# A change to a kernel

A Trainium2 kernel in raw Bass. Each change is traced through the code before it is run; then its result is given, and at the end why.

## The inputs

From the reference program:

~~~python
D_MODEL = 1024
BATCH = 1
SEQ = 256
DEPTH = 2
GRID_W = 64
CTX_LEN = 256
HEAD_DIM = 64
HA = 4
DA = HEAD_DIM
HB = 8
KVB = 2
GB = HB // KVB
DH = HEAD_DIM
WINDOW = 128
BLOCK = 128
ROPE_BASE = 10000.0
N_EXPERTS = 16
N_GROUPS = 4
EXPERTS_PER_GROUP = N_EXPERTS // N_GROUPS
TOP_K = 2
D_EXPERT = 512
MOE_CHUNK = 128
EPS = 1e-6
NEG = -1e30
D_QA = HA * 2 * DA
D_VA = HA * 2 * DA
D_QB = HB * DH
D_KB = KVB * DH
D_IN = 2 * D_QA + D_VA + D_QB + 2 * D_KB
D_MIX_OUT = HA * 2 * DA + HB * DH
SPLITS = (D_QA, 2 * D_QA, 2 * D_QA + D_VA, 2 * D_QA + D_VA + D_QB, 2 * D_QA + D_VA + D_QB + D_KB)
kernel_name = "hybrid_diffattn_swa_moe_dit_block"
_drawn_inputs = setup_inputs
def setup_inputs(seed: int = 0) -> dict:
    key = jax.random.key(seed)
    ks = jax.random.split(key, 20)
    def nrm(k, shape, s):
        return jax.random.normal(k, shape, jnp.float32) * s
    return {
        "x": nrm(ks[0], (BATCH, SEQ, D_MODEL), 1.0),
        "c": nrm(ks[1], (BATCH, D_MODEL), 1.0),
        "ctx": nrm(ks[2], (BATCH, CTX_LEN, D_MODEL), 1.0),
        "c_ctx": nrm(ks[3], (D_MODEL,), 1.0),
        "w_ada": nrm(ks[4], (DEPTH, D_MODEL, 6 * D_MODEL), 0.5 * D_MODEL ** -0.5),
        "b_ada": nrm(ks[5], (DEPTH, 6 * D_MODEL), 0.02),
        "norm_attn": 1.0 + nrm(ks[6], (DEPTH, D_MODEL), 0.05),
        "norm_ffn": 1.0 + nrm(ks[7], (DEPTH, D_MODEL), 0.05),
        "w_in": nrm(ks[8], (DEPTH, D_MODEL, D_IN), D_MODEL ** -0.5),
        "w_out": nrm(ks[9], (DEPTH, D_MIX_OUT, D_MODEL), D_MIX_OUT ** -0.5),
        "lambda_qk": nrm(ks[10], (DEPTH, 4, DA), 0.1),
        "subln": 1.0 + nrm(ks[11], (DEPTH, 2 * DA), 0.05),
        "sink": nrm(ks[12], (DEPTH, HB), 0.5),
        "w_router": nrm(ks[13], (D_MODEL, N_EXPERTS), D_MODEL ** -0.5),
        "b_router": nrm(ks[14], (N_EXPERTS,), 0.01),
        "w1": nrm(ks[15], (DEPTH, N_EXPERTS, D_MODEL, D_EXPERT), D_MODEL ** -0.5),
        "w3": nrm(ks[16], (DEPTH, N_EXPERTS, D_MODEL, D_EXPERT), D_MODEL ** -0.5),
        "w2": nrm(ks[17], (DEPTH, N_EXPERTS, D_EXPERT, D_MODEL), D_EXPERT ** -0.5),
        "norm_final": 1.0 + nrm(ks[18], (D_MODEL,), 0.05),
    }
def setup_inputs(seed=0):
    import zlib
    import numpy as np
    out = dict(_drawn_inputs(seed))
    spreads = {}
    factors = {'lambda_qk': 3.661, 'sink': 24.006, 'subln': 2.9}
    for name, (base, spread) in spreads.items():
        noise = np.random.default_rng([zlib.crc32(name.encode()), seed]).standard_normal(out[name].shape)
        drawn = base * np.exp(spread * noise) if base else spread * noise
        out[name] = __import__('jax').numpy.asarray(drawn.astype(out[name].dtype))
    for name, factor in factors.items():
        out[name] = (out[name] * factor).astype(out[name].dtype)
    return out
~~~

## The kernel

This version passes the check below. Parts that the changes do not touch are left out, as marked.

~~~python
import math
from contextlib import ExitStack
import numpy as np
import concourse.bass as bass
from concourse import mybir
P = 128
DM, SEQ, CTX, DEPTH = 1024, 256, 256, 2
GRID_W = 64
HA, HB, KVB, DH = 4, 8, 2, 64
NE, NG, EPG, TOPK, DE = 16, 4, 4, 2, 512
EPS, NEG = 1e-6, -1e30
ROPE_BASE = 10000.0
KC = DM // P
TT = (SEQ + CTX) // P
LT = SEQ // P
TOK = SEQ + CTX
D_IN = 2304
N_ADA = 6 * DM // 512
TILE = 64
MAXT = TOK // TILE
MAXW = TOK // P
SLOTCOLS = 4096
SCALE = DH ** -0.5
C_ID, C_TRI, C_MB, C_ROPE = 0, 128, 256, 512
C_DEC, C_DECG, C_EB, C_TOK, C_H, C_THR = 768, 784, 788, 804, 808, 809
C_BEF = C_THR + MAXW
C_ALL = C_BEF + NE * NE
# ... lines 28 to 54 left out
    def __init__(self, eng, sem):
        self.eng, self.sem, self.n = eng, sem, 0
    def step(self, ins):
        ins.then_inc(self.sem, 1)
        self.n += 1
        self.eng.wait_ge(self.sem, self.n)
def build(nc, a):
    f32, bf16, i32 = mybir.dt.float32, mybir.dt.bfloat16, mybir.dt.int32
    ALU, ACT, AX = mybir.AluOpType, mybir.ActivationFunctionType, mybir.AxisListType
    ds = bass.ds
    mod_d = nc.dram_tensor("mod_d", [DEPTH, 2, 6 * DM], f32).ap()
    h_d = [nc.dram_tensor(f"h_d{l}", [TOK, DM], f32).ap() for l in range(DEPTH)]
    list_d = [nc.dram_tensor(f"list_d{l}", [NE * TOK, 1], f32).ap() for l in range(DEPTH)]
    y_d = [nc.dram_tensor(f"y_d{l}", [TOPK * P * (TT if l == 0 else LT) + TOK, DM], f32).ap() for l in range(DEPTH)]
    qtiles = [list(range(TT)), list(range(LT))]
    UNITS = ["ka", "va", "kvb", "qa", "qb"]
    UCOL = {"qa": (0, 512), "ka": (512, 512), "va": (1024, 512), "qb": (1536, 512), "kvb": (2048, 256)}
    PROJ = [(l, u, t) for l in range(DEPTH) for u in UNITS
            for t in (range(TT) if u in ("ka", "va", "kvb") else qtiles[l])]
    by_dve = lambda u, t: t < LT and u != "va"
    POST = {True: [s for s in PROJ if by_dve(s[1], s[2])], False: [s for s in PROJ if not by_dve(s[1], s[2])]}
    TR = [s for s in PROJ if s[1] != "va"]
    ATT = [(l, qt, kind, j) for l in range(DEPTH) for qt in qtiles[l] for kind in ("diff", "gqa") for j in (0, 1)]
    WOUT = [(l, t, n) for l in range(DEPTH) for t in qtiles[l] for n in (0, 1)]
    ADA = [(l, n) for l in range(DEPTH) for n in range(N_ADA)]
    first_ada = 4
    heads_in = {"diff": 2, "gqa": 4}
    att0 = [n for n, u in enumerate(ATT) if u[0] == 0]
    rest = list(range(first_ada, len(ADA)))
    ada_at = {n: [] for n in range(len(ATT))}
    for i, x in enumerate(rest):
        ada_at[att0[i * len(att0) // len(rest)]].append(x)
    TU = ["c"]
    for l in range(DEPTH):
        TU += [("mod", l)] + [("hT", l, k) for k in range(KC)]
        TU += [("tr",) + s for s in TR if s[0] == l]
        units = [n for n, u in enumerate(ATT) if u[0] == l]
        for i, n in enumerate(units):
            TU += [("att", n, c) for c in range(heads_in[ATT[n][2]])]
            if i % 4 == 0 and i:
                TU += [("mix", l, ATT[n][1] - 1, h) for h in (0, 1)]
        TU += [("mix", l, qtiles[l][-1], h) for h in (0, 1)]
        TU += [("rt", l, t, h) for t in qtiles[l] for h in (0, 1)]
        TU += [("list", l)]
    tix = {key: i for i, key in enumerate(TU)}
    RS, col = {}, 0
    rs_order = []
    for l in range(DEPTH):
        evs = [("attn", l, TT, DM)] + [("sub", l, qt, HA, 128) for qt in qtiles[l]] + \
              [("ffn", l, t, 1, DM) for t in qtiles[l]]
        if l == DEPTH - 1:
            evs += [("fin", LT, DM)]
        for e in evs:
            RS[e[:-2]] = (col, e[-2], e[-1], len(rs_order))
            rs_order.append(e[:-2])
            col += e[-2]
    n_rs = col
    with ExitStack() as ctx:
        def sb(name, shape, dt=f32):
            return ctx.enter_context(nc.sbuf_tensor(name, shape, dt))
        def sem(name):
            return ctx.enter_context(nc.semaphore(name))
        ring = sb("ring", [P, 6, SLOTCOLS])
        X = sb("X", [P, TT, DM])
        hT = sb("hT", [P, KC, TOK])
        R2 = sb("R2", [P, 9728])
        R3 = sb("R3", [P, 5120])
        modrow = sb("modrow", [P, DEPTH * N_ADA, 128])
        cst = sb("cst", [P, C_ALL])
        wr = sb("wr", [P, KC, NE])
# ... lines 125 to 171 left out
        PT = R3[:, 2048:4096].rearrange("p (b k q) -> p b k q", b=4, k=4)
# ... lines 173 to 191 left out
        S = ctx.enter_context(nc.psum_tensor("S", [P, 4, 512], f32))
        T = [ctx.enter_context(nc.psum_tensor(f"T{i}", [P, 512], f32)) for i in range(2)]
        O = ctx.enter_context(nc.psum_tensor("O", [P, 512], f32))
        AUX = ctx.enter_context(nc.psum_tensor("AUX", [P, 512], f32))
        mc_view = mc[:, :].rearrange("p (i x q) -> p x q i", i=2, x=first_ada)
        def mod_view(bank):
            return bank[:, :].rearrange("p (x q r) -> p x q r", x=first_ada, q=4)[:, :, :, 0:2]
        ut_bank = [S[:, 2, :], AUX]
        slot_full = [sem(f"slot_full{i}") for i in range(6)]
        names = """consts_in x_in small_in router_in bias_in clear_done bank_clear zero_list list_zeroed c_ready
            ada_done ada_out mod_stored1 mod_stored2 coeff_ready proj_done post_dve post_act t_full t_free_act
            t_free_dve act_ssq dve_ssq rstd_ready xn_ready scores_done negm_ready exps_done norm_done
            pv_done places_ready o_out mix_ready wout_done wout_out ga_in ab_in gf_in nfin_in ab_ready h_ready h_stored0 h_stored1
# ... lines 205 to 212 left out
        def load(key, slot, src):
            count[slot] += 16
            loads.append((key, slot, src, last.get(slot)))
            where[key] = (slot, count[slot])
        def cols(w, c0, n):
            return w[:, c0:c0 + n].rearrange("(k p) n -> p k n", p=P)
        def load_ada(x, slot):
            l, n = ADA[x]
            load(("ada", x), slot, cols(a["w_ada"][l], 512 * n, 512))
            last[slot] = (s["ada_done"], x + 1)
        def load_in(l, u, slot):
            load(("in", l, u), slot, cols(a["w_in"][l], *UCOL[u]))
            t_last = max(i for i, st in enumerate(PROJ) if st[:2] == (l, u))
            last[slot] = (s["proj_done"], t_last + 1)
        def load_out(l, n, slot):
            load(("out", l, n), slot, cols(a["w_out"][l], 512 * n, 512))
            last[slot] = (s["wout_done"], 1 + max(i for i, st in enumerate(WOUT) if st[0] == l))
        def expert_src(l, e, part):
            w = a[("w1", "w3", "w2")[part]]
            if isinstance(e, int):
                one = w[l, e]
            else:
                one = w[l, ds(e, 1)].rearrange("a k n -> (a k) n")
            return one.rearrange("(k p) n -> p k n", p=P)
        def load_expert(l, e, part):
            load(("e", l, e, part), 3 * (e % 2) + part, expert_src(l, e, part))
        for x in range(first_ada):
            load_ada(x, x)
        for u, slot in zip(UNITS, (4, 5, 0, 1, 2)):
            load_in(0, u, slot)
        for i, x in enumerate(rest):
            load_ada(x, 3 + i % 3)
            if i == 2:
                for part in range(3):
                    load_expert(0, 0, part)
        for n in (0, 1):
            load_out(0, n, 3 + (len(rest) + n) % 3)
        loads.append("rows0")
        for part in range(3):
            load_expert(0, 1, part)
        loads.append("experts0")
        for i in range(6):
            count[i] += 16 * (NE // 2 - 1)
            last[i] = None
        for u, slot in zip(UNITS, (0, 1, 2, 3, 4)):
            load_in(1, u, slot)
        load_out(1, 0, 5)
        for part in range(3):
            load_expert(1, 0, part)
        load_out(1, 1, 4)
        load_expert(1, 1, 0)
        loads.append("rows1")
        for part in (1, 2):
            load_expert(1, 1, part)
        loads.append("experts1")
        def slot_view(slot, k):
            return ring[:, slot, :].rearrange("p (k n) -> p k n", k=k)
        block = ctx.enter_context(nc.Block())
        @block.sync
        def _(sp):
            def rows(l):
                streams = (0, 1) if l == 0 else (0,)
                sp.wait_ge(s["mod_stored1" if l == 0 else "mod_stored2"], 16 * 4)
                n_att = 1 + max(n for n, u in enumerate(ATT) if u[0] == l)
                sp.wait_ge(s["pv_done"], n_att)
                for i in streams:
# ... lines 279 to 288 left out
            for item in loads:
                if item in ("rows0", "rows1"):
                    rows(int(item[-1]))
                elif item in ("experts0", "experts1"):
# ... lines 293 to 295 left out
                    with sp.Fori(1, NE // 2) as pair:
                        for half in range(2):
                            n = sp.value_load(ntile[0:1, l, ds(2 * pair + (half - 2), 1)], min_val=1, max_val=MAXW)
                            sp.reg_add(n_items, n_items, n)
                            for part, used in enumerate(("up1_done", "up3_done", "down_done")):
                                slot = 3 * half + part
                                sp.wait_ge(s["slots_ready"], l + 1)
# ... lines 303 to 316 left out
                else:
                    key, slot, src, free = item
                    if len(flying) >= 2:
                        sp.wait_ge(*flying[-2])
                    flying.append((slot_full[slot], where[key][1]))
                    if free is not None:
                        sp.wait_ge(*free)
                    k, n = src.shape[1], src.shape[2]
# ... lines 325 to 333 left out
        def _(pool):
# ... lines 335 to 344 left out
            def rsqrt(key):
                c0, w, n, i = RS[key]
                self_.step(pool.tensor_scalar(rstd[:, c0:c0 + w], ssq[:, c0:c0 + w], 1.0 / n, EPS, ALU.mult, ALU.add))
                pool.tensor_tensor(rstd[:, c0:c0 + w], rstd[:, c0:c0 + w], mhalf[:, 0:w], ALU.pow).then_inc(s["rstd_ready"], 1)
            def store_mod(l, n0, n1, stored):
                pool.wait_ge(s["ada_out"], l * N_ADA + n1)
                for q in range(4):
                    dst = mod_d[l].rearrange("i (n q c) -> q i n c", q=4, c=128)[q, :, n0:n1, :]
                    pool.dma_start(dst, modrow[32 * q:32 * q + 2, l * N_ADA + n0:l * N_ADA + n1, :]).then_inc(s[stored], 16)
            n_items = pool.alloc_register("pool_items")
            pool.reg_mov(n_items, 0)
            have, stored, n_gathers, n_more = (pool.alloc_register(f"pool_{n}") for n in ("have", "stored", "gathers", "more"))
            pool.reg_mov(n_gathers, 0)
            pool.reg_mov(n_more, 0)
            tiles = pool.alloc_register("pool_tiles")
            wide = pool.alloc_register("pool_wide")
            n_ssq = 0
            for l in range(DEPTH):
                n_ssq += TT
                pool.wait_ge(s["act_ssq"], n_ssq)
                rsqrt(("attn", l))
                for i, qt in enumerate(qtiles[l]):
                    pool.wait_ge(s["dve_ssq"], 1 + i + (0 if l == 0 else len(qtiles[0])))
                    rsqrt(("sub", l, qt))
                if l == 0:
                    store_mod(0, first_ada, N_ADA, "mod_stored1")
                    store_mod(1, first_ada, N_ADA, "mod_stored2")
                for t in qtiles[l]:
                    n_ssq += 1
                    pool.wait_ge(s["act_ssq"], n_ssq)
                    rsqrt(("ffn", l, t))
                pool.wait_ge(s["list_zeroed"], 16 * DEPTH)
                pool.wait_ge(s["places_ready"], l + 1)
                base = 32 * (0 if l == 0 else len(qtiles[0]))
                for t in qtiles[l]:
                    for k in range(2):
                        pool.indirect_dma_start(
                            out=list_d[l], out_offset=bass.IndirectOffsetOnAxis(ap=slot_ix[:, l, k, t:t + 1], axis=0),
                            in_=cst[:, C_TOK + t:C_TOK + t + 1], in_offset=None).then_inc(s["list_scattered"], 16)
                pool.wait_ge(s["list_scattered"], base + 32 * len(qtiles[l]))
                for h in range(2):
                    pool.dma_start(lst[:, h, :], list_d[l].rearrange("(p c) o -> p (c o)", p=P)).then_inc(s["list_in"], 16)
                pool.wait_ge(s["gix_ready"], l + 1)
                for b in range(2):
                    pool.wait_ge(s[f"h_stored{b}"], 8 * (len(qtiles[0]) + (len(qtiles[1]) if l else 0)))
                rows_of_h = h_d[l][0:P * len(qtiles[l]), :].rearrange("t (h d) -> (t h) d", h=2)
                def gather(column, buf, free, count):
                    pool.reg_add(n_gathers, n_gathers, 1)
                    pool.wait_ge(s["gix_ready"], l + 1)
                    pool.wait_ge(s[free], count)
                    pool.tensor_copy(ix_next[:, buf:buf + 1], g_ix[:, column]).then_inc(s["ix_ready"], 1)
                    pool.wait_ge(s["gix_ready"], l + 1)
                    pool.wait_ge(s["ix_ready"], n_gathers)
                    pool.indirect_dma_start(
                        out=xg[:, buf, :], out_offset=None, in_=rows_of_h,
                        in_offset=bass.IndirectOffsetOnAxis(ap=ix_next[:, buf:buf + 1], axis=0)
                    ).then_inc(s[("first_gathered0", "first_gathered1", "more_gathered")[buf]], 16)
                def gather_more(column):
                    gather(column, 2, "more_flipped", n_more)
                    pool.reg_add(n_more, n_more, 1)
                def load_wide(e):
                    pool.wait_ge(s["gix_ready"], l + 1)
                    pool.reg_mov(wide, pool.value_load(nwide[0:1, l, e], min_val=0, max_val=MAXW))
# ... lines 408 to 430 left out
                for t in qtiles[l]:
                    for k in range(2):
                        pool.indirect_dma_start(
                            out=yk[t][:, k, :], out_offset=None, in_=y_d[l][0:TOPK * P * len(qtiles[l]), :],
                            in_offset=bass.IndirectOffsetOnAxis(ap=row_ix[:, l, k, t:t + 1], axis=0)
                        ).then_inc(s[f"y_gathered{t}"], 16)
# ... lines 437 to 440 left out
        def _(act):
# ... lines 442 to 456 left out
            def full(key):
                act.wait_ge(s["t_full"], tix[key] + 1)
                return T[0]
            def mine(key):
                return tix[key] % 2 == 0
            def copy(out, in_):
                return act.activation(out, in_, ACT.Copy)
# ... lines 464 to 468 left out
            def square_sum(t, key, c):
                c0 = RS[key][0]
                if squares[0]:
                    act.wait_ge(s["act_ssq"], squares[0])
                squares[0] += 1
                act.activation(junk, X[:, t, :], ACT.Square, accum_out=ssq[:, c0 + c:c0 + c + 1]).then_inc(s["act_ssq"], 1)
# ... lines 475 to 480 left out
            for l in range(DEPTH):
# ... lines 482 to 502 left out
                def post(i):
# ... lines 504 to 511 left out
                    if j >= 2:
                        act.wait_ge(s["t_full"], tix[("tr",) + TR[j - 2]] + 1)
                    if u == "kvb":
                        src = S[:, i % 4, 0:128].rearrange("p (v o d) -> p v o d", v=2, o=1).to_broadcast([P, 2, 2, 64])
# ... lines 516 to 519 left out
                def take(key, dst, src_cols, c):
                    full(key)
                    src = T[0][:, 0:src_cols].rearrange("p (c t) -> p c t", c=c)
                    copy(dst, src).then_inc(s["t_free_act"], 1)
                idx = [i for i, st in enumerate(PROJ) if st[0] == l]
                for i in idx + [None]:
                    if i is not None:
                        post(i)
                    prev = (i - 1) if i is not None else idx[-1]
                    if prev >= idx[0] and PROJ[prev][1] != "va" and mine(("tr",) + PROJ[prev]):
                        _, u, t = PROJ[prev]
                        dst = {"ka": kaT, "qa": qaT, "qb": qbT, "kvb": kbT}[u]
                        c = 2 if u == "kvb" else 4
                        take(("tr",) + PROJ[prev], dst[:, :, t * P:(t + 1) * P], c * P, c)
                units = [n for n, u in enumerate(ATT) if u[0] == l]
                for i, n in enumerate(units):
                    _, qt, kind, j = ATT[n]
                    k0 = 0 if qt < LT else SEQ
                    act.wait_ge(s["negm_ready"], n + 1)
                    if i:
                        act.wait_ge(s["t_full"], tix[("att", n - 1, heads_in[ATT[n - 1][2]] - 1)] + 1)
                    else:
                        act.wait_ge(s["t_full"], max(tix[("tr",) + st] for st in TR if st[0] == l) + 1)
                    if kind == "gqa":
                        act.activation(sexp[:, n % 2, :], sdif[:, :], ACT.Exp)
                    for b in range(4):
                        ins = act.activation(Pm[:, b, 0:TOK - k0], S[:, b, 0:TOK - k0], ACT.Exp, bias=negm[:, b:b + 1],
                                             scale=SCALE, accum_out=sums[:, n % 2, b:b + 1])
                    ins.then_inc(s["exps_done"], 1)
                    nk = (TOK - k0) // P
                    for c in range(heads_in[kind]):
                        if mine(("att", n, c)):
                            take(("att", n, c), PT[:, c, 0:nk, :], nk * P, nk)
                    done = [qt - 1] if i % 4 == 0 and i else []
                    if i == len(units) - 1:
                        done.append(qt)
                    for q in done:
                        for h in (0, 1):
                            if mine(("mix", l, q, h)):
                                take(("mix", l, q, h), hT[:, 4 * h:4 * h + 4, q * P:(q + 1) * P], 512, 4)
                base = 0 if l == 0 else len(qtiles[0])
                w0 = WOUT.index((l, 0, 0))
                for i, t in enumerate(qtiles[l]):
                    act.wait_ge(s["wout_out"], w0 + 2 * i + 2)
                    square_sum(t, ("ffn", l, t), 0)
                    act.wait_ge(s["h_ready"], base + i + 1)
                    act.dma_start(h_d[l][t * P:(t + 1) * P, :], hb[:, i % 2, :]).then_inc(s[f"h_stored{i % 2}"], 16)
                    for h in (0, 1):
                        if mine(("rt", l, t, h)):
                            take(("rt", l, t, h), hTs[:, 4 * h:4 * h + 4, :], 512, 4)
                nt = len(qtiles[l])
                act.wait_ge(s["logits_done"], base + nt)
                act.activation(junk[:, 0:nt * NE], AUX[:, 0:nt * NE], ACT.Tanh, scale=0.5).then_inc(s["sig_done"], 1)
                if mine(("list", l)):
                    full(("list", l))
                    act.activation(g_ix[:, P:P + MAXT], T[0][:, 0:MAXT], ACT.Identity, bias=cst[:, C_H:C_H + 1], scale=2.0)
                    act.activation(g_ix[:, 0:P], T[0][:, 0:P], ACT.Identity, bias=cst[:, C_H:C_H + 1],
                                   scale=2.0).then_inc(s["t_free_act"], 1)
                firsts = (NE + 1) * l
                def take_tokens(buf, part, bank, flipped, count, ready):
                    act.wait_ge(s["slots_ready"], l + 1)
                    act.wait_ge(s[flipped], count)
                    copy(xT[:, buf, :, :, 64 * part:64 * part + 64],
                         bank[:, :].rearrange("p (j h t) -> p j h t", j=4, h=2)).then_inc(s[ready], 1)
                def take_more(buf, part):
                    act.reg_add(n_more, n_more, 1)
                    take_tokens(buf, part, T[1], "more_flipped", n_more, "more_ready")
                def load_wide(e):
                    act.reg_mov(wide, act.value_load(nwide[0:1, l, e], min_val=0, max_val=MAXW))
                def item(half, row, is_wide, pair, first):
# ... lines 590 to 602 left out
                    act.wait_ge(s["down_done"], down)
                    if not first:
                        act.wait_ge(s["y_stored"], before)
                    if is_wide:
# ... lines 607 to 648 left out
        def _(dve):
            ch = Chain(dve, s["dve_self"])
            def full(key):
                dve.wait_ge(s["t_full"], tix[key] + 1)
                return T[1]
            def mine(key):
                return tix[key] % 2 == 1
            def bc(ap, shape):
                return ap.to_broadcast(shape)
# ... lines 658 to 663 left out
            dve.tensor_scalar(cs[:, :, :], cth[:, :].rearrange("p (i k) -> p k i", i=2), 0.5, None, ALU.mult).then_inc(s["c_ready"], 1)
            def ada_out(x):
                dve.wait_ge(s["ada_done"], x + 1)
                dve.tensor_tensor(modrow[:, x, :], modrow[:, x, :], AUX[:, 0:128], ALU.add).then_inc(s["ada_out"], 1)
            dve.wait_ge(s["bias_in"], 16 * 4)
            for x in range(2):
# ... lines 670 to 673 left out
            for l in range(DEPTH):
# ... lines 675 to 683 left out
                if mine(("mod", l)):
                    full(("mod", l))
                    dve.tensor_copy(mc_view, mod_view(T[1])).then_inc(s["t_free_dve"], 1)
                dve.wait_ge(t_free[tix[("mod", l)] % 2], tix[("mod", l)] // 2 + 1)
                for i in range(2):
                    ins = dve.scalar_tensor_tensor(Ac[:, i, :], mc[:, 16 * i + 8:16 * i + 16], 1.0, ng[:, KC * l:KC * l + KC], ALU.add, ALU.mult)
# ... lines 690 to 698 left out
                if l == 0:
# ... lines 700 to 708 left out
                    for m in range(DEPTH):
                        lam_init = 0.8 - 0.6 * math.exp(-0.3 * m)
                        ch.step(dve.tensor_tensor(nlam[:, m:m + 1], lexp[:, 2 * m + 1:2 * m + 2], lexp[:, 2 * m:2 * m + 1], ALU.subtract))
                        ch.step(dve.tensor_scalar(nlam[:, m:m + 1], nlam[:, m:m + 1], -lam_init, None, ALU.add))
                def rope(src, heads, t, outs):
                    n = heads * 64
                    v = lambda ap: ap[:, 0:n].rearrange("p (h x b f) -> p h x b f", h=heads, x=2, b=2)
# ... lines 716 to 720 left out
                    for b in range(2):
                        ins = dve.tensor_tensor(v(rope_t2)[:, :, :, b, :], v(src)[:, :, :, 1 - b, :],
                                                bc(sinv[:, :, :, b, :], [P, heads, 2, 16]), ALU.mult)
                    ch.step(ins)
                    for out in outs:
                        ins = dve.tensor_tensor(out, rope_t1[:, 0:n].rearrange("p (h d) -> p h d", h=heads),
                                                rope_t2[:, 0:n].rearrange("p (h d) -> p h d", h=heads), ALU.add)
                    return ins
                def post(i):
                    _, u, t = PROJ[i]
                    if not by_dve(u, t):
                        return
                    dve.wait_ge(s["proj_done"], i + 1)
                    j = TR.index(PROJ[i])
                    if j >= 2:
                        dve.wait_ge(s["t_full"], tix[("tr",) + TR[j - 2]] + 1)
                    src = S[:, i % 4, :]
                    if u == "kvb":
# ... lines 739 to 744 left out
                def take(key, dst, src_cols, c):
                    full(key)
                    dve.tensor_copy(dst, T[1][:, 0:src_cols].rearrange("p (c t) -> p c t", c=c)).then_inc(s["t_free_dve"], 1)
                idx = [i for i, st in enumerate(PROJ) if st[0] == l]
                for i in idx + [None]:
                    if i is not None:
                        post(i)
                    prev = (i - 1) if i is not None else idx[-1]
                    if prev >= idx[0] and PROJ[prev][1] != "va" and mine(("tr",) + PROJ[prev]):
                        _, u, t = PROJ[prev]
                        dst = {"ka": kaT, "qa": qaT, "qb": qbT, "kvb": kbT}[u]
                        c = 2 if u == "kvb" else 4
                        take(("tr",) + PROJ[prev], dst[:, :, t * P:(t + 1) * P], c * P, c)
                units = [n for n, u in enumerate(ATT) if u[0] == l]
                def row_max(n):
                    _, qt, kind, j = ATT[n]
                    k0 = 0 if qt < LT else SEQ
                    dve.wait_ge(s["scores_done"], n + 1)
                    ch.step(dve.tensor_reduce(rm[:, :], S[:, :, 0:TOK - k0], AX.X, ALU.max))
                    if kind == "diff":
                        dve.tensor_scalar(negm[:, :], rm[:, :], -SCALE, None, ALU.mult).then_inc(s["negm_ready"], 1)
                    else:
                        ch.step(dve.scalar_tensor_tensor(negm[:, :], rm[:, :], -SCALE, nsink[:, l, 4 * j:4 * j + 4], ALU.mult, ALU.min))
                        dve.tensor_tensor(sdif[:, :], negm[:, :], sinkb[:, l, 4 * j:4 * j + 4], ALU.add).then_inc(s["negm_ready"], 1)
                row_max(units[0])
                for i, n in enumerate(units):
                    _, qt, kind, j = ATT[n]
                    nkey = TOK if qt < LT else CTX
                    dve.wait_ge(s["exps_done"], n + 1)
                    sm, rc = sums[:, n % 2, :], rec[:, n % 2, :]
                    if kind == "gqa":
                        ch.step(dve.tensor_tensor(sm, sm, sexp[:, n % 2, :], ALU.add))
                    ch.step(dve.reciprocal(rc, sm))
                    if kind == "diff":
                        ch.step(dve.tensor_scalar(rec[:, n % 2, 1::2], rec[:, n % 2, 1::2], nlam[:, l:l + 1], None, ALU.mult))
                        for h in range(2):
                            ch.step(dve.tensor_scalar(Pm[:, 2 * h, 0:nkey], Pm[:, 2 * h, 0:nkey], rc[:, 2 * h:2 * h + 1], None, ALU.mult))
                            dve.scalar_tensor_tensor(Pm[:, 2 * h, 0:nkey], Pm[:, 2 * h + 1, 0:nkey], rc[:, 2 * h + 1:2 * h + 2],
                                                     Pm[:, 2 * h, 0:nkey], ALU.mult, ALU.add).then_inc(s["norm_done"], 1)
                    if i + 1 < len(units):
                        row_max(n + 1)
                    nk = nkey // P
                    for x in ada_at[n]:
                        ada_out(x)
                    for c in range(heads_in[kind]):
                        if mine(("att", n, c)):
                            take(("att", n, c), PT[:, c, 0:nk, :], nk * P, nk)
                    dve.wait_ge(s["pv_done"], n + 1)
                    if kind == "diff":
                        if j == 0 and i:
                            dve.wait_ge(s["t_full"], tix[("mix", l, qt - 1, 1)] + 1)
                        dve.tensor_copy(mix[:, 256 * j:256 * j + 256], O[:, 0:256]).then_inc(s["o_out"], 1)
                        if j == 1:
                            dve.wait_ge(s["o_out"], n + 1)
                            ch.step(dve.tensor_tensor(tmp[:, :], mix[:, 0:512], mix[:, 0:512], ALU.mult))
                            c0 = RS[("sub", l, qt)][0]
                            dve.tensor_reduce(ssq[:, c0:c0 + HA], tmp[:, :].rearrange("p (h d) -> p h d", h=HA), AX.X,
                                              ALU.add).then_inc(s["dve_ssq"], 1)
                    else:
                        dve.tensor_tensor(mix[:, 512 + 256 * j:768 + 256 * j].rearrange("p (h d) -> p h d", h=4),
                                          O[:, 0:256].rearrange("p (h d) -> p h d", h=4),
                                          bc(rc.rearrange("p (h o) -> p h o", o=1), [P, 4, 64]), ALU.mult).then_inc(s["o_out"], 1)
                        if j == 1:
                            c0, _, _, ev = RS[("sub", l, qt)]
                            dve.wait_ge(s["rstd_ready"], ev + 1)
                            mv = mix[:, 0:512].rearrange("p (h d) -> p h d", h=HA)
                            ch.step(dve.tensor_tensor(mv, mv, bc(rstd[:, c0:c0 + HA].rearrange("p (h o) -> p h o", o=1), [P, HA, 128]), ALU.mult))
                            dve.tensor_tensor(mv, mv, bc(subb[:, l, :].rearrange("p (o d) -> p o d", o=1), [P, HA, 128]),
                                              ALU.mult).then_inc(s["mix_ready"], 1)
                    done = [qt - 1] if i % 4 == 0 and i else []
                    if i == len(units) - 1:
                        done.append(qt)
                    for q in done:
                        for h in (0, 1):
                            if mine(("mix", l, q, h)):
                                take(("mix", l, q, h), hT[:, 4 * h:4 * h + 4, q * P:(q + 1) * P], 512, 4)
                streams = 2 if l == 0 else 1
                dve.wait_ge(s["ga_in"], 32 if l == 0 else 48)
                w0 = WOUT.index((l, 0, 0))
                def residual(t):
                    for n in range(2):
                        w = WOUT.index((l, t, n))
                        if w:
                            dve.wait_ge(s["wout_out"], w)
                        dve.wait_ge(s["wout_done"], w + 1)
                        ch.step(dve.tensor_tensor(tmp[:, :], S[:, w % 4, :], gA[:, t // LT, n * 512:(n + 1) * 512], ALU.mult))
                        xs = X[:, t, n * 512:(n + 1) * 512]
                        dve.tensor_tensor(xs, xs, tmp[:, :], ALU.add).then_inc(s["wout_out"], 1)
                def ffn_input(i, t):
                    c0, _, _, ev = RS[("ffn", l, t)]
                    dve.wait_ge(s["rstd_ready"], ev + 1)
                    if i >= 2:
                        dve.wait_ge(s[f"h_stored{i % 2}"], 16 * (base // 2 + i // 2))
                        dve.wait_ge(s["t_full"], tix[("rt", l, t - 2, 1)] + 1)
                    ch.step(dve.scalar_tensor_tensor(hb[:, i % 2, :], X[:, t, :], rstd[:, c0:c0 + 1], Af[:, t // LT, :], ALU.mult, ALU.mult))
                    dve.tensor_tensor(hb[:, i % 2, :], hb[:, i % 2, :], Bf[:, t // LT, :], ALU.add).then_inc(s["h_ready"], 1)
                def take_rt(t):
                    for h in (0, 1):
                        if mine(("rt", l, t, h)):
                            take(("rt", l, t, h), hTs[:, 4 * h:4 * h + 4, :], 512, 4)
# ... lines 845 to 851 left out
                dve.wait_ge(s["ab_ready"], l + 1)
                for i, t in enumerate(qtiles[l]):
                    ffn_input(i, t)
                    take_rt(t)
                    if i + 1 < nt:
                        residual(t + 1)
                W = nt * NE
                R = [junk[:, 64 * i:64 * i + W] for i in range(14)]
                g4 = lambda ap: ap.rearrange("p (a e) -> p a e", e=EPG)
                G = [junk[:, 896 + 16 * i:896 + 16 * i + nt * NG] for i in range(8)]
# ... lines 862 to 871 left out
                def best(vals, top, onehot, dec_, up_, view, top_view):
                    ch.step(dve.tensor_reduce(top, view(vals), AX.X, ALU.max))
                    ch.step(dve.tensor_tensor(view(e1), view(vals), up_(top), ALU.is_equal))
                    ch.step(dve.tensor_tensor(view(e1), view(e1), dec_, ALU.mult))
                    ch.step(dve.tensor_reduce(top_view, view(e1), AX.X, ALU.max))
                    ch.step(dve.tensor_tensor(view(onehot), view(e1), up_(top_view), ALU.is_equal))
# ... lines 878 to 899 left out
                def places(start, out):
                    ch.step(dve.tensor_tensor(te(R[9]), rank, bc(start.rearrange("p (o e) -> p o e", o=1), [P, nt, NE]), ALU.add))
                    for k, oh in enumerate((o1, o2)):
                        ch.step(dve.tensor_tensor(R[10 + k], R[9], oh, ALU.mult))
                    for k in range(2):
                        ch.step(dve.tensor_reduce(G[k][:, 0:nt], te(R[10 + k]), AX.X, ALU.add))
                    for k in range(2):
                        ins = dve.tensor_copy(out[:, l, k, 0:nt], G[k][:, 0:nt])
                    return ins
# ... lines 909 to 930 left out
                if mine(("list", l)):
                    full(("list", l))
                    dve.tensor_scalar(g_ix[:, P:P + MAXT], T[1][:, 0:MAXT], 2.0, cst[:, C_H:C_H + 1], ALU.mult, ALU.add)
                    dve.tensor_scalar(g_ix[:, 0:P], T[1][:, 0:P], 2.0, cst[:, C_H:C_H + 1], ALU.mult, ALU.add).then_inc(s["t_free_dve"], 1)
                dve.wait_ge(t_free[tix[("list", l)] % 2], tix[("list", l)] // 2 + 1)
                dve.tensor_copy(tmp[:, 0:1], cst[:, C_H:C_H + 1]).then_inc(s["gix_ready"], 1)
                dve.wait_ge(s["slots_ready"], l + 1)
# ... lines 938 to 975 left out
        def _(pe):
            def weights(key):
                slot, n = where[key]
                pe.wait_ge(slot_full[slot], n)
                return slot
            def bank(key):
                k = tix[key]
                if k >= 2:
                    pe.wait_ge(t_free[k % 2], k // 2)
                return T[k % 2]
            def taken(key):
                k = tix[key]
                pe.wait_ge(t_free[k % 2], k // 2 + 1)
            def transposes(key, srcs):
                b, at = bank(key), 0
                for src in srcs:
                    rows = src.shape[0]
                    ins = pe.transpose(b[0:src.shape[1], at:at + rows], src, cst[0:rows, C_ID:C_ID + rows])
                    at += rows
                ins.then_inc(s["t_full"], 1)
            pe.wait_ge(s["consts_in"], 64)
            transposes("c", [crow])
            pe.wait_ge(s["c_ready"], 1)
            pe.wait_ge(s["bank_clear"], 1)
            def ada(x):
                slot = weights(("ada", x))
                if x:
                    pe.wait_ge(s["ada_out"], x)
                w = slot_view(slot, KC)
                for k in range(KC):
                    for q in range(4):
                        ins = pe.matmul(AUX[32 * q:32 * q + 2, 0:128], cs[:, k, :], w[:, k, 128 * q:128 * q + 128],
                                        start=(k == 0), stop=(k == KC - 1))
                ins.then_inc(s["ada_done"], 1)
# ... lines 1010 to 1017 left out
            for l in range(DEPTH):
                nt = len(qtiles[l])
                base = 0 if l == 0 else len(qtiles[0])
                pe.wait_ge(s["ada_out"], l * N_ADA + first_ada)
                transposes(("mod", l), [modrow[:, l * N_ADA + x, :] for x in range(first_ada)])
                pe.wait_ge(s["xn_ready"], TT * (l + 1))
# ... lines 1024 to 1027 left out
                def posted(i):
                    eng = by_dve(*PROJ[i][1:])
                    pe.wait_ge(s["post_dve" if eng else "post_act"], POST[eng].index(PROJ[i]) + 1)
                def tr(st):
                    posted(PROJ.index(st))
                    j = TR.index(st)
                    n = 2 if st[1] == "kvb" else 4
                    transposes(("tr",) + st, [stage[:, j % 2, c * P:(c + 1) * P] for c in range(n)])
# ... lines 1036 to 1053 left out
                for eng in (True, False):
                    pe.wait_ge(s["post_dve" if eng else "post_act"], len([st for st in POST[eng] if st[0] <= l]))
                units = [n for n, u in enumerate(ATT) if u[0] == l]
                def scores(n):
                    _, qt, kind, j = ATT[n]
                    k0 = 0 if qt < LT else SEQ
                    nkey = TOK - k0
                    q = slice(qt * P, (qt + 1) * P)
                    for b in range(4):
                        r = slice(64 * (b % 2), 64 * (b % 2) + 64)
                        biased = kind == "gqa" and qt < LT
                        if kind == "diff":
                            c = 2 * j + b // 2
                            lhs, rhs = qaT[r, c, q], kaT[r, c, k0:TOK]
                        else:
                            lhs, rhs = qbT[r, 2 * j + b // 2, q], kbT[r, j, k0:TOK]
                        ins = pe.matmul(S[:, b, 0:nkey], lhs, rhs, start=True, stop=not biased)
                    if biased:
                        blk = (1 - qt) * P
                        for b in range(4):
                            ins = pe.matmul(S[:, b, blk:blk + P], ident, cst[:, C_MB + P * qt:C_MB + P * qt + P],
                                            start=False, stop=True)
                    ins.then_inc(s["scores_done"], 1)
                def heads(n):
                    _, qt, kind, j = ATT[n]
                    t0 = 0 if qt < LT else LT
                    nk = TT - t0
                    nh = heads_in[kind]
                    def flip(c):
                        if kind == "diff":
                            pe.wait_ge(s["norm_done"], 2 * diffs[n] + c + 1)
                        else:
                            pe.wait_ge(s["exps_done"], n + 1)
                        row = 2 * c if kind == "diff" else c
                        transposes(("att", n, c), [Pm[:, row, kb * P:(kb + 1) * P] for kb in range(nk)])
                    def product(c):
                        taken(("att", n, c))
                        if c == 0 and n:
                            pe.wait_ge(s["o_out"], n)
                        for kb in range(nk):
                            if kind == "diff":
                                h = 2 * j + c
                                out, v = O[:, 128 * c:128 * c + 128], Va[:, t0 + kb, 128 * h:128 * h + 128]
                            else:
                                out, v = O[:, 64 * c:64 * c + 64], Vb[:, t0 + kb, 64 * j:64 * j + 64]
                            ins = pe.matmul(out, PT[:, c, kb, :], v, start=(kb == 0), stop=(kb == nk - 1))
                        return ins
                    flip(0)
                    for c in range(nh):
                        if c + 1 < nh:
                            flip(c + 1)
                        ins = product(c)
                    ins.then_inc(s["pv_done"], 1)
                diffs, d = {}, 0
                for n, u in enumerate(ATT):
                    diffs[n] = d
                    d += u[2] == "diff"
                def mixT(qt):
                    pe.wait_ge(s["mix_ready"], base + qt + 1)
                    for h in (0, 1):
                        transposes(("mix", l, qt, h), [mix[:, (4 * h + c) * P:(4 * h + c + 1) * P] for c in range(4)])
                scores(units[0])
                for i, n in enumerate(units):
                    if i + 1 < len(units):
                        pe.wait_ge(s["exps_done"], n + 1)
                        scores(n + 1)
                    for x in ada_at[n]:
                        ada(x)
                    heads(n)
                    if i % 4 == 0 and i:
                        mixT(ATT[n][1] - 1)
                mixT(qtiles[l][-1])
                slots = [weights(("out", l, n)) for n in (0, 1)]
                def out_proj(t):
                    for n in range(2):
                        w = WOUT.index((l, t, n))
                        if t == qtiles[l][0] and n == 0:
                            pe.wait_ge(s["exps_done"], units[-1] + 1)
                        if w - 4 >= WOUT.index((l, 0, 0)):
                            pe.wait_ge(s["wout_out"], w - 3)
                        if n == 0:
                            taken(("mix", l, t, 0))
                            taken(("mix", l, t, 1))
                        wv = slot_view(slots[n], KC)
                        for k in range(KC):
                            ins = pe.matmul(S[:, w % 4, :], hT[:, k, t * P:(t + 1) * P], wv[:, k, :],
                                            start=(k == 0), stop=(k == KC - 1))
                        ins.then_inc(s["wout_done"], 1)
                def logits(i, t):
                    pe.wait_ge(s["h_ready"], base + i + 1)
                    for h in (0, 1):
                        transposes(("rt", l, t, h), [hb[:, i % 2, (4 * h + c) * P:(4 * h + c + 1) * P] for c in range(4)])
                    for h in (0, 1):
                        taken(("rt", l, t, h))
                    for k in range(KC):
                        ins = pe.matmul(AUX[:, t * NE:(t + 1) * NE], hTs[:, k, :], wr[:, k, :], start=(k == 0), stop=(k == KC - 1))
                    ins.then_inc(s["logits_done"], 1)
                if l == 0:
                    pe.wait_ge(s["ada_out"], len(ADA))
                    pe.wait_ge(s["router_in"], 16)
                out_proj(0)
                for i, t in enumerate(qtiles[l]):
                    if i + 1 < nt:
                        out_proj(t + 1)
                    logits(i, t)
                pe.wait_ge(s["mask_ready"], l + 1)
                pe.wait_ge(s["sig_done"], l + 1)
                for t in range(nt):
                    for p_ in range(t + 1):
                        pe.matmul(AUX[:, 128 + t * NE:128 + (t + 1) * NE], tri_b if p_ == t else one_b,
                                  mask_b[:, p_ * NE:(p_ + 1) * NE], start=(p_ == 0), stop=(p_ == t))
                for p_ in range(nt):
                    ins = pe.matmul(AUX[:, 256:256 + NE], one_b, mask_b[:, p_ * NE:(p_ + 1) * NE],
                                    start=(p_ == 0), stop=(p_ == nt - 1))
                ins.then_inc(s["ranks_done"], 1)
                pe.wait_ge(s["list_in"], 32 * (l + 1))
                transposes(("list", l), [lst.rearrange("p h s -> p (h s)")])
                firsts = (NE + 1) * l
                def flip_tokens(buf, bank, gathered, count, flipped):
                    pe.wait_ge(s[gathered], count)
                    for j in range(4):
                        ins = pe.transpose(bank[:, j * P:(j + 1) * P], xg[:, buf, j * P:(j + 1) * P], ident)
                    ins.then_inc(s[flipped], 1)
                def flip_more():
                    pe.reg_mov(emptied, pe.snap(n_more, min_val=0, max_val=64))
                    pe.reg_add(n_more, n_more, 1)
                    pe.reg_mov(have, 16 * pe.snap(n_more, min_val=0, max_val=64))
                    pe.wait_ge(s["slots_ready"], l + 1)
                    pe.wait_ge(s["more_ready"], emptied)
                    flip_tokens(2, T[1], "more_gathered", have, "more_flipped")
                def load_wide(e):
                    pe.reg_mov(wide, pe.value_load(nwide[0:1, l, e], min_val=0, max_val=MAXW))
                def item(half, pair, is_wide, first):
# ... lines 1187 to 1214 left out
                    nc_ = 2 if is_wide else 1
                    for c, (made, done) in enumerate((("ua_done", "uta_done"), ("ub_done", "utb_done"))):
                        pe.wait_ge(s["slots_ready"], l + 1)
                        pe.wait_ge(s[made], now)
# ... lines 1219 to 1265 left out
_INS = ["x", "c", "ctx", "c_ctx", "w_ada", "b_ada", "norm_attn", "norm_ffn", "w_in", "w_out", "lambda_qk",
        "subln", "sink", "w_router", "b_router", "w1", "w3", "w2", "norm_final"]
def kernel(**inputs):
    import concourse.bacc as bacc
    from concourse.bass_utils import run_bass_kernel_spmd
    nc = bacc.Bacc("TRN2", target_bir_lowering=False, num_devices=1)
    arrays = {f"in_{n}": np.ascontiguousarray(inputs[n]) for n in _INS}
    arrays["in_consts"] = constants()
    aps = {n[3:]: nc.dram_tensor(n, v.shape, mybir.dt.from_np(v.dtype), kind="ExternalInput").ap()
           for n, v in arrays.items()}
    aps["out"] = nc.dram_tensor("out", (1, SEQ, DM), mybir.dt.float32, kind="ExternalOutput").ap()
    build(nc, aps)
    r = run_bass_kernel_spmd(nc, [arrays], core_ids=[0])
    return r.results[0]["out"]
~~~

## The check

Each version is built for the chip and then run in the instruction-level simulator with its race detector on. The run must end, and the outputs must be finite and agree with the reference within bounds. A version can fail by a data race, a semaphore race, a deadlock, NaN or inf, wrong values, a read of memory that it has not written, or a refusal by the build. The simulator fills memory that was never written with NaN and refuses most reads of bytes that still belong to an earlier tile.

## Change 1, to the kernel above

~~~diff
--- before.py
+++ after.py
@@ -79,11 +79,12 @@
     ADA = [(l, n) for l in range(DEPTH) for n in range(N_ADA)]
     first_ada = 4
     heads_in = {"diff": 2, "gqa": 4}
-    att0 = [n for n, u in enumerate(ATT) if u[0] == 0]
-    rest = list(range(first_ada, len(ADA)))
+    rest = [list(range(first_ada, N_ADA + first_ada)), list(range(N_ADA + first_ada, len(ADA)))]
     ada_at = {n: [] for n in range(len(ATT))}
-    for i, x in enumerate(rest):
-        ada_at[att0[i * len(att0) // len(rest)]].append(x)
+    for l in range(DEPTH):
+        units = [n for n, u in enumerate(ATT) if u[0] == l][:-1]
+        for i, x in enumerate(rest[l]):
+            ada_at[units[i * len(units) // len(rest[l])]].append(x)
     TU = ["c"]
     for l in range(DEPTH):
         TU += [("mod", l)] + [("hT", l, k) for k in range(KC)]
@@ -240,13 +241,13 @@
             load_ada(x, x)
         for u, slot in zip(UNITS, (4, 5, 0, 1, 2)):
             load_in(0, u, slot)
-        for i, x in enumerate(rest):
+        for i, x in enumerate(rest[0]):
             load_ada(x, 3 + i % 3)
             if i == 2:
                 for part in range(3):
                     load_expert(0, 0, part)
         for n in (0, 1):
-            load_out(0, n, 3 + (len(rest) + n) % 3)
+            load_out(0, n, 3 + (len(rest[0]) + n) % 3)
         loads.append("rows0")
         for part in range(3):
             load_expert(0, 1, part)
@@ -257,6 +258,8 @@
         for u, slot in zip(UNITS, (0, 1, 2, 3, 4)):
             load_in(1, u, slot)
         load_out(1, 0, 5)
+        for i, x in enumerate(rest[1]):
+            load_ada(x, i % 4)
         for part in range(3):
             load_expert(1, 0, part)
         load_out(1, 1, 4)
@@ -368,6 +371,7 @@
                     rsqrt(("sub", l, qt))
                 if l == 0:
                     store_mod(0, first_ada, N_ADA, "mod_stored1")
+                else:
                     store_mod(1, first_ada, N_ADA, "mod_stored2")
                 for t in qtiles[l]:
                     n_ssq += 1
@@ -536,13 +540,14 @@
                     _, qt, kind, j = ATT[n]
                     k0 = 0 if qt < LT else SEQ
                     act.wait_ge(s["negm_ready"], n + 1)
-                    if i:
-                        act.wait_ge(s["t_full"], tix[("att", n - 1, heads_in[ATT[n - 1][2]] - 1)] + 1)
-                    else:
+                    if not i:
                         act.wait_ge(s["t_full"], max(tix[("tr",) + st] for st in TR if st[0] == l) + 1)
                     if kind == "gqa":
                         act.activation(sexp[:, n % 2, :], sdif[:, :], ACT.Exp)
                     for b in range(4):
+                        if i:
+                            c = b // 2 if ATT[n - 1][2] == "diff" else b
+                            act.wait_ge(s["t_full"], tix[("att", n - 1, c)] + 1)
                         ins = act.activation(Pm[:, b, 0:TOK - k0], S[:, b, 0:TOK - k0], ACT.Exp, bias=negm[:, b:b + 1],
                                              scale=SCALE, accum_out=sums[:, n % 2, b:b + 1])
                     ins.then_inc(s["exps_done"], 1)
@@ -784,8 +789,6 @@
                     if i + 1 < len(units):
                         row_max(n + 1)
                     nk = nkey // P
-                    for x in ada_at[n]:
-                        ada_out(x)
                     for c in range(heads_in[kind]):
                         if mine(("att", n, c)):
                             take(("att", n, c), PT[:, c, 0:nk, :], nk * P, nk)
@@ -811,6 +814,8 @@
                             ch.step(dve.tensor_tensor(mv, mv, bc(rstd[:, c0:c0 + HA].rearrange("p (h o) -> p h o", o=1), [P, HA, 128]), ALU.mult))
                             dve.tensor_tensor(mv, mv, bc(subb[:, l, :].rearrange("p (o d) -> p o d", o=1), [P, HA, 128]),
                                               ALU.mult).then_inc(s["mix_ready"], 1)
+                    for x in ada_at[n]:
+                        ada_out(x)
                     done = [qt - 1] if i % 4 == 0 and i else []
                     if i == len(units) - 1:
                         done.append(qt)
@@ -1117,9 +1122,9 @@
                     if i + 1 < len(units):
                         pe.wait_ge(s["exps_done"], n + 1)
                         scores(n + 1)
+                    heads(n)
                     for x in ada_at[n]:
                         ada(x)
-                    heads(n)
                     if i % 4 == 0 and i:
                         mixT(ATT[n][1] - 1)
                 mixT(qtiles[l][-1])
@@ -1148,8 +1153,8 @@
                     for k in range(KC):
                         ins = pe.matmul(AUX[:, t * NE:(t + 1) * NE], hTs[:, k, :], wr[:, k, :], start=(k == 0), stop=(k == KC - 1))
                     ins.then_inc(s["logits_done"], 1)
+                pe.wait_ge(s["ada_out"], rest[l][-1] + 1)
                 if l == 0:
-                    pe.wait_ge(s["ada_out"], len(ADA))
                     pe.wait_ge(s["router_in"], 16)
                 out_proj(0)
                 for i, t in enumerate(qtiles[l]):
~~~

### Trace

**Step 1. The diff, hunk by hunk.**
- Schedule: `rest` becomes two lists, and `ada_at` spreads each over its own layer's units except the last.
- Loads, layer 0: only `rest[0]` goes to slots `3 + i % 3`, and the slots of `load_out(0, n, ...)` follow its length.
- Loads, layer 1: `load_ada(x, i % 4)` is added after `load_out(1, 0, 5)`.
- Pool: `store_mod(1, ...)` moves to the second trip.
- ACT: the wait before overwriting `Pm` is now per row `b`.
- DVE: `ada_out` moves after the mix work of a unit.
- PE: `ada(x)` moves after `heads(n)`.
- PE: before `out_proj(0)` the wait is `ada_out >= rest[l][-1] + 1` in each layer.

**Step 2. The schedule in numbers.** N_ADA is 12 and ADA has 24 entries. `rest[0]` is 4..15 and `rest[1]` is 16..23. Layer 0 has 16 units, 15 usable, and `i*15//12` gives 0,1,2,3,5,6,7,8,10,11,12,13. Layer 1 has units 16..23, 7 usable, and `i*7//8` gives 0,0,1,2,3,4,5,6. So unit 16 holds 16 and 17, and units 17..22 hold one each. The x order stays ascending, as the counts `x` and `x + 1` need. Layer 1's `("mod", 1)` needs `ada_out >= 16`, that is 12..15, all made in layer 0.

**Step 3. Ring slots, layer 0.** ADA 4..15 fill slots 3,4,5 four times. The last users are x=13 in slot 3, 14 in slot 4 and 15 in slot 5. `load_out(0, n)` takes 3 and 4, waiting for `ada_done` 14 and 15. Expert (0,1) then waits for `wout_done` 8 on slots 3 and 4 and `ada_done` 16 on slot 5. Can the in-order load stream block itself? ADA 7 in slot 3 waits for `ada_done` 5, from unit 0, which needs only loads issued earlier. `rows0` needs `pv_done` 16 and `mod_stored1`, and both output weights are loaded before it. No cycle appears.

**Step 4. Ring slots, layer 1.** Slots 0..3 first hold ka, va, kvb, qa. ADA 16..19 wait for those units' `proj_done`, and ADA 20..23 wait for `ada_done` 17..20. Experts (1,0) in 0,1,2 wait for `ada_done` 21,22,23. `load_out(1, 1, 4)` waits for qb's projections. Expert (1,1,0) in slot 3 waits for `ada_done` 24. The wait for 23 is met by unit 21, before PE asks for the output weights after unit 23, so nothing circles. `where` records the new cumulative `count`, so `weights` sees each load's own value. How `item` forms its expert counts is left out.

**Step 5. PE against DVE after the moves.** PE order is now scores(n+1), heads(n), ada(x), mixT. DVE order is row_max(n+1), takes, `pv_done`, copy to `mix`, `ada_out(x)`, mix takes. In units with i%4 == 0 and i nonzero, DVE waits for `tix[("mix", l, qt - 1, 1)] + 1` before its copy, while PE issues that mix after ada. Could PE's ada wait for DVE there? `ada(x)` waits for `ada_out >= x`, met by the previous ada. Local units 4, 8 and 12 hold at most one ada, so that previous one lies in an earlier unit. PE therefore gets to mixT, and DVE continues. A pair there would deadlock, but the only pair is in unit 16, local i = 0, where `if j == 0 and i` is false: DVE drains 16 and PE then issues 17.

**Step 6. Other DVE waits on that path.** At gqa j=1 DVE waits for `rstd_ready`, from Pool after `dve_ssq`. Pool's layer-1 `store_mod`, waiting for `ada_out` 24, stands after both `sub` events, so DVE is not held by it. ADA 23 is in unit 22, and its `ada_out` follows that unit's mix copy. Unit 23 needs the last `sub` rstd, which Pool issues before `store_mod`. That order closes it.

**Step 7. AUX in layer 1.** ADA now writes `AUX[32 * q:32 * q + 2, 0:128]` after logits, ranks and token work used this bank. Are those old readers ordered? PE passes `xn_ready >= 8` first. The expert readers feed the down products and y that layer-1 X gathers; their exact lines are partly left out. Afterwards `pe.wait_ge(s["ada_out"], 24)` precedes out_proj and so the logits, closing the reuse in that direction; in layer 0 the wait for 16 does it.

**Step 8. Stale AUX rows.** `modrow[:, x, :] + AUX[:, 0:128]` reads all 128 partitions, though matmuls write two per quadrant. In layer 0 the rest come from the cleared bank; in layer 1 they hold older products. Does that reach a result? Entries 16..23 are read only by `store_mod`, at `32 * q:32 * q + 2`. The mod transposes, which take all rows, read 12..15, finished in layer 0. The Trainium skill's PSUM page says a `first_mm` matmul clears bits, not data, and overwrites its outputs, so the used rows hold the new sum: `start=(k == 0)` opens each quadrant's group, and quadrants are independent. The stale values are computed data, previously written; the visible users (logits, ranks) are finite.

**Step 9. The `Pm` waits.** Unit n's exp of row b overwrites the previous unit's row. For a previous gqa, flip c reads row c and the wait is on c=b. For a previous diff, flip c reads row 2c, and row 2c+1 is read by the DVE instruction that increments `norm_done`, on which flip c waits. `c = b // 2` maps 0,1 to flip 0 and 2,3 to flip 1, so both are covered. `sums` and `sexp` alternate by n % 2, and their readers from n-2 ended in `ch.step` before DVE raised `negm_ready` for n. The early `sexp` write therefore meets no reader.

**Step 10. Modulation rows and `cs`.** `rows(1)` waits for `mod_stored2` at 64, four stores each incrementing by 16, issued after `ada_out` 24. It stands on SP after loads already shown to finish, and DVE takes the gate only after `ga_in`. `cs` must now survive into layer 1; its allocation is left out, so whether it shares storage is undecided here.

**Step 11. Weighing.** No fault follows from the printed lines. The riskiest access is layer 1's ada product in AUX, closed before by `xn_ready` and after by the `ada_out` wait for 24. The nearest deadlock is closed by the one-ada load of units with a mixT. The remaining doubt is in hidden storage and expert counts. The forecast is a pass.

Verdict before the run: it passes the check (chance of passing: 82 in 100).

### Result

The version passed the check.

## Why change 1 passed

A near version deadlocked:

~~~text
DeadlockException: Deadlock detected!
simulate(): machine quiescent with 42 timeline(s) still parked — deadlock:
  core 0 I-1310: parked on SemWait { wait: SyncWait { sync_type: semaphore, id: 124, ant_name: Some("t_full"), wait_mode: sem_ge_imm, wait_value: Some(29), wait_reg: None }, receive_overhead_ns: 8 }
  core 0 I-2899: parked on SemWait { wait: SyncWait { sync_type: semaphore, id: 116, ant_name: Some("ada_done"), wait_mode: sem_ge_imm, wait_value: Some(5), wait_reg: None }, receive_overhead_ns: 7 }
[cut]
~~~

From that version to this one:

~~~diff
--- before.py
+++ after.py
@@ -541,11 +541,12 @@
                     k0 = 0 if qt < LT else SEQ
                     act.wait_ge(s["negm_ready"], n + 1)
-                    if i:
-                        act.wait_ge(s["t_full"], tix[("att", n - 1, heads_in[ATT[n - 1][2]] - 1)] + 1)
-                    else:
+                    if not i:
                         act.wait_ge(s["t_full"], max(tix[("tr",) + st] for st in TR if st[0] == l) + 1)
                     if kind == "gqa":
                         act.activation(sexp[:, n % 2, :], sdif[:, :], ACT.Exp)
                     for b in range(4):
+                        if i:
+                            c = b // 2 if ATT[n - 1][2] == "diff" else b
+                            act.wait_ge(s["t_full"], tix[("att", n - 1, c)] + 1)
                         ins = act.activation(Pm[:, b, 0:TOK - k0], S[:, b, 0:TOK - k0], ACT.Exp, bias=negm[:, b:b + 1],
                                              scale=SCALE, accum_out=sums[:, n % 2, b:b + 1])
@@ -789,6 +790,4 @@
                         row_max(n + 1)
                     nk = nkey // P
-                    for x in ada_at[n]:
-                        ada_out(x)
                     for c in range(heads_in[kind]):
                         if mine(("att", n, c)):
@@ -816,4 +815,6 @@
                             dve.tensor_tensor(mv, mv, bc(subb[:, l, :].rearrange("p (o d) -> p o d", o=1), [P, HA, 128]),
                                               ALU.mult).then_inc(s["mix_ready"], 1)
+                    for x in ada_at[n]:
+                        ada_out(x)
                     done = [qt - 1] if i % 4 == 0 and i else []
                     if i == len(units) - 1:
~~~

The order between PE and DVE inside one attention unit keeps the version alive. PE now runs `heads(n)` before `ada(x)`. `product(c)` begins with `taken(("att", n, c))`, and for an odd `tix` DVE must free that bank with `take`. `ada_out(x)` waits for `ada_done >= x + 1`, which PE raises only after the heads. DVE must therefore run its takes before `ada_out`. It does: `ada_out(x)` now stands after the takes, the `pv_done` wait and the mix work.

The near version left `ada_out` before the takes. In unit 0, `ada_at[0]` holds 4, so DVE waits for `ada_done >= 5`. Keys `("att", 0, 0)` and `("att", 0, 1)` have `tix` 26 and 27. PE waits for DVE to take 27, so it never reaches `ada(4)`: a circle. The two versions also differ in ACT's wait before it overwrites `Pm`, but in the near version that wait for unit 1 is for `t_full` 28, which `flip(1)` of unit 0 meets before `product(0)`, so it is no part of the circle.

The message fits. I-2899 waits for `ada_done` 5; likely it is `ada_out(4)`, though SP's load of ADA 7 waits for the same value. I-1310 waits for `t_full` 29, likely ACT's take of `("att", 1, 0)`, `tix` 28, which PE never fills.

In the kernel before the change, PE ran `ada(x)` before `heads(n)`, which protected the old DVE place. The rule, a wait needs a reachable increment, comes from the code and message.

The trace in hindsight. Step 5 decided it, but only in part: it sets down both new orders, then tests mixT and not the odd-bank `take` that `product(1)` needs.

Step 11 is false: "The nearest deadlock is closed by the one-ada load of units with a mixT". The near version circles in unit 0, which has one ada and no mixT.

Step 8 is false: "read only by `store_mod`". The in-place add in `ada_out` also reads `modrow[:, x, :]`; its conclusion stands.

The other recounted numbers hold. Steps 4, 7 and 10 rested on left-out lines for expert counts, old AUX readers and the storage of `cs`. The pass settles these for this simulated run; no chip run is shown.

To carry over. When one engine's work is moved behind another block in its loop, check that the partner's wait for that work also moves behind everything that block needs from the partner, starting with the first trip.
